# A change to a kernel

A Trainium2 kernel in raw Bass. Each change is traced through the code before it is run; then its result is given, and at the end why.

## The inputs

From the reference program:

~~~python
D_MODEL = 1024
BATCH = 1
SEQ = 512
DEPTH = 1
DEC_BATCH = 8
DEC_SEQ = 8
PAST_LEN = 4096
PAGE_SIZE = 128
EPS = 1e-6
D_FF = ((8 * D_MODEL // 3 + 127) // 128) * 128
GLA_WIDTH = D_MODEL // 2
GLA_HEADS = 4
GLA_DV = GLA_WIDTH // GLA_HEADS
GLA_DK = GLA_DV // 2
GLA_QK_WIDTH = GLA_HEADS * GLA_DK
GLA_GATE_RANK = 16
GLA_TAU = 16.0
GLA_CHUNK = 16
S5_WIDTH = D_MODEL - GLA_WIDTH
S5_P = 16
S5_GROUPS = S5_WIDTH // S5_P
S5_N = 64
S5_DT_MIN = 0.001
S5_DT_MAX = 0.1
MIX_WIDTH = GLA_WIDTH + S5_WIDTH
CROSS_HEADS = 4
CROSS_DH = D_MODEL // CROSS_HEADS
MEM_LEN = 256
IN_SIZES = (GLA_QK_WIDTH, GLA_QK_WIDTH, GLA_WIDTH, GLA_GATE_RANK, GLA_WIDTH, S5_WIDTH)
IN_WIDTH = sum(IN_SIZES)
SPLIT_POINTS = tuple(int(s) for s in np.cumsum(IN_SIZES)[:-1])
kernel_name = "hymba_gla_s5_macaron_decode_step"
~~~

The reference program's inputs, by name, type and shape:

~~~text
x_prompt: float32 [1, 512, 1024]
x_sample: float32 [8, 8, 1024]
state_gla: float32 [1, 8, 4, 64, 128]
state_s5_re: float32 [1, 8, 32, 64]
state_s5_im: float32 [1, 8, 32, 64]
cache_mem_k: float32 [1, 8, 256, 4, 256]
cache_mem_v: float32 [1, 8, 256, 4, 256]
mem_prompt: float32 [1, 256, 1024]
g_ffn1: float32 [1, 1024]
w_ffn1_gu: float32 [1, 1024, 5632]
w_ffn1_down: float32 [1, 2816, 1024]
g_mix: float32 [1, 1024]
w_in: float32 [1, 1024, 2064]
w_gla_gate: float32 [1, 16, 256]
b_gla_gate: float32 [1, 256]
g_gla_out: float32 [1, 128]
s5_lambda_re: float32 [1, 32, 64]
s5_lambda_im: float32 [1, 32, 64]
s5_log_dt: float32 [1, 32]
s5_b_re: float32 [1, 32, 64, 16]
s5_b_im: float32 [1, 32, 64, 16]
s5_c_re: float32 [1, 32, 16, 64]
s5_c_im: float32 [1, 32, 16, 64]
s5_d: float32 [1, 32, 16]
s5_w_glu: float32 [1, 32, 16, 16]
s5_b_glu: float32 [1, 32, 16]
w_out: float32 [1, 1024, 1024]
g_cross: float32 [1, 1024]
g_mem: float32 [1, 1024]
w_cq: float32 [1, 1024, 1024]
w_ckv: float32 [1, 1024, 2048]
w_co: float32 [1, 1024, 1024]
g_ffn2: float32 [1, 1024]
w_ffn2_gu: float32 [1, 1024, 5632]
w_ffn2_down: float32 [1, 2816, 1024]
g_final: float32 [1024]
~~~

## The kernel

This version passes the check below. Parts that the changes do not touch are left out, as marked.

~~~python
import math
from contextlib import ExitStack
import concourse.bass as bass
from concourse import mybir
F32 = mybir.dt.float32
F32R = mybir.dt.float32r
I32 = mybir.dt.int32
ALU = mybir.AluOpType
ACT = mybir.ActivationFunctionType
AX = mybir.AxisListType.X
P = 128
D = 1024
KD = D // P
TP, NB, BT = 512, 8, 8
TS = NB * BT
T = TP + TS
TH = T // 2
NT = (T + P - 1) // P
F = 2816
FT = F // P
FGROUPS = (8, 8, 6)
# ... lines 22 to 27 left out
G, N5, P5 = 32, 64, 16
L5 = 8
# ... lines 30 to 38 left out
MW = 10752
# ... lines 40 to 42 left out
def hymba_kernel(nc, A, O, consts):
    with ExitStack() as ctx:
# ... lines 45 to 50 left out
        def S(name):
            if name not in sems:
                sems[name] = ctx.enter_context(nc.semaphore(name))
            return sems[name]
# ... lines 55 to 65 left out
        xh = sb("xh", [P, KD, T], F32R)
        xl = sb("xl", [P, KD, T], F32R)
# ... lines 68 to 74 left out
        sq = sb("sq", [P, 2, T])
# ... lines 76 to 80 left out
        AR = sb("AR", [P, 16 * T + MW])
        PR = AR[:, 0:16 * T].rearrange("p (f t) -> p f t", t=T)
        MM = AR[:, 16 * T:16 * T + MW]
        def view(base, at, *dims):
            n = 1
            for d in dims:
                n *= d
            v = base[:, at:at + n]
            if len(dims) == 1:
                return v
            names = "abcd"[:len(dims)]
            return v.rearrange(f"p ({' '.join(names)}) -> p {' '.join(names)}",
                               **{k: d for k, d in zip(names[1:], dims[1:])})
        PS = ctx.enter_context(nc.psum_tensor("PS", [P, 8, 512], F32))
        def bank(b, *dims, at=0, rows=P):
            n = 1
            for d in dims:
                n *= d
            v = PS[0:rows, :, :].rearrange("p b n -> p (b n)")[:, b * 512 + at:b * 512 + at + n]
            if len(dims) == 1:
                return v
            names = "abcd"[:len(dims)]
            return v.rearrange(f"p ({' '.join(names)}) -> p {' '.join(names)}",
                               **{k: d for k, d in zip(names[1:], dims[1:])})
        zb = gua[:, 1:3, :]
        QP = view(Hs, 0, 2, T)
        KS = PR[:, 6:8, :]
        TOT = {1: zb, 2: gs.rearrange("p (f n) -> p f n", f=2), 4: view(MM, 10384, 2, T // 4), 8: view(MM, 8896, 2, T // 8),
# ... lines 109 to 128 left out
        CA = view(MM, 0, G, L5 + 1, P5)
        tc = view(MM, 4608, G, C5P)
        sg = view(MM, 6656, G, C5P)
        sm = view(cst, C_SCAN, 15, G)
        x0 = view(MM, 9776, NB, G)
        s1 = view(MM, 10032, NB, G)
# ... lines 135 to 137 left out
        bU, bV, BV, Bb = (view(AR, 512 * i, G, P5) for i in range(4))
        cU, cV = (view(AR, 2048 + 512 * i, G, P5) for i in range(2))
        pr, pi = (view(AR, 3072 + 288 * i, G, L5 + 1) for i in range(2))
        prr, pir = (view(AR, 3648 + 256 * i, G, L5) for i in range(2))
        x0s = view(AR, 4160, NB, G)
        dd = AR[0:P5, 4416:4416 + G]
        prep = AR[:, 4448:5120]
        WT = view(AR, 5120, G, L5, P5)
# ... lines 146 to 173 left out
        PT = view(AR, 8 * T, H, 2, TP)
        KB = [view(Hs, 2048 * i, 2, D) for i in range(4)]
        KB += [view(Xs, 4096, 2, D), view(Xs, 6144, 2, D), KB[0], KB[1]]
        VB = [KB[2], KB[3], KB[4], KB[5], view(MM, 0, 2, D), view(MM, 2048, 2, D), view(AR, 2048, 2, D), KB[4]]
        KBT = [[view(Hs, 8192, 2, M), view(Hs, 8704, 2, M), view(AR, 8704, 2, M), view(MM, 10240, 2, M)],
               [view(Xs, 2048 + 512 * i, 2, M) for i in range(4)]]
        pp = view(Xs, 0, H, M)
        att = view(Xs, 1024, 16)
        os = view(Xs, 1040, 2, M)
        attd = view(Xs, 1552, 16)
        ppd = view(Xs, 8192, 2, M)
        qz = view(MM, 8192, KD, NB, 4 * BT)
        PTz = view(AR, 0, 2, H, NB, 4 * BT)
# ... lines 187 to 193 stand in the diff
        kept = [view(acc, 0, 2, TH), view(cst, C_SCAN + 15 * G, 2, TH)]
        sum3 = view(MM, 10240, HK, P)
        sums124 = bank(4, 3, HK * P)
        e1, e2, e4, e5 = (sq[:, i // 2, i % 2 * TH:i % 2 * TH + TH] for i in range(4))
        A11, A12, S1, S2, S4, A22, S3 = range(7)
        def operand(v, j, low):
            if j >= A22:
                return (xl if low else xh)[:, 0:HK, TH + P * (j - A22):TH + P * (j - A22 + 1)]
            return view(ARr, 16 * T + 1024 * (5 * (v % 2) + j) + 512 * low, HK, P)
# ... lines 203 to 212 left out
        groups = []
# ... lines 214 to 241 left out
        FIRST_UNIT = [0]
# ... lines 243 to 249 left out
        def after(v):
# ... lines 251 to 268 left out
        x_hi, x_lo = S("x_hi"), S("x_lo")
        acc_zero = S("acc_zero")
        ss, rt, r_ready = S("ss"), S("rt"), S("r_ready")
        g_scaled, g_act, hid, hid_hi, hid_lo = (S(n) for n in (
            "g_scaled", "g_act", "hid", "hid_hi", "hid_lo"))
        gla_out, s5_out, kv_out = S("gla_out"), S("s5_out"), S("kv_out")
# ... lines 275 to 281 stand in the diff
            return 3 * r if r <= 4 else 12 + 2 * (r - 4)
        block = ctx.enter_context(nc.Block())
        class Mark:
            def __init__(self, eng):
                self.eng, self.n = eng, {}
            def __call__(self, ins, name, by=1):
                ins.then_inc(S(name), by)
# ... lines 289 to 293 left out
        def _(e):
# ... lines 295 to 297 left out
            def parameters(i):
                with nc.allow_non_contiguous_dma(reason="16-column rows of w_in, small parameters"):
                    if i == 1:
# ... lines 301 to 303 left out
                        e.dma_start(sm[:, 0, :], A["s5_log_dt"].broadcast_to([P, G])).then_inc(S("d_s5"), 16)
# ... lines 305 to 356 left out
            for n in range(4, groups[W_O]["n0"] + 4):
# ... lines 358 to 371 left out
                if 0 <= s0 < L5:
                    e.wait_ge(S("tt_zero"), 1)
                    e.wait_ge(S("dve_points"), POINT["ktd_ok"])
                    for s in (s0, s0 + 1):
                        e.dma_start(TT[P5 * s:P5 * s + P5, :, P5 * s:P], Kt[:, :, 0:P - P5 * s]).then_inc(S("tt_in"), 16)
                if n == groups[KV]["n0"] + 5:
# ... lines 378 to 380 left out
                    e.wait_ge(S("dve_points"), POINT["s1o_ok"])
# ... lines 382 to 411 left out
        def _(e):
# ... lines 413 to 417 left out
            def sums(m):
# ... lines 419 to 423 left out
                for k in range(KD - 1 if m == 4 else KD):
# ... lines 425 to 427 left out
                    e.tensor_tensor(acc[:, 0:T], acc[:, 0:T], sq[:, k % 2, :], ALU.add).then_inc(acc_ready, 1)
            mark = Mark(e)
            TTT, TSC = e.tensor_tensor, e.tensor_scalar
            def own(ins):
                mark(ins, "pool_own")
            def point(ins, value):
                ins.then_inc(S("pool_points"), 1)
                e.wait_ge(S("pool_points"), value)
            def mul(o, a, b):
                own(TTT(o, a, b, ALU.mult))
# ... lines 438 to 453 left out
            def times(o_r, o_i, a_r, a_i, b_r, b_i, u, v):
                mul(u, a_r, b_r)
                mul(v, a_i, b_i)
                own(TTT(o_r, u, v, ALU.subtract))
                mul(u, a_r, b_i)
                mul(v, a_i, b_r)
                own(TTT(o_i, u, v, ALU.add))
            def one_col(t, j):
                return t[:, :, j:j + 1].rearrange("p g a -> p (g a)")
            def wide(t, n):
                return t[:, :, None].broadcast_to([P, G, n])
            def s5_chain():
                dt, dr, th, mag, r8, sn, cs, lr, li, t0, t1, t2, fr, fi = (sm[:, i, :] for i in range(14))
                e.wait_ge(S("prep_in"), 4)
# ... lines 468 to 491 left out
            def s5_parameters():
                dt, dr, th, mag, r8, sn, cs, lr, li, t0, t1, t2, fr, fi = (sm[:, i, :] for i in range(14))
# ... lines 494 to 507 left out
                for w in (1, 2, 4):
                    times(pr[:, :, w + 1:2 * w + 1], pi[:, :, w + 1:2 * w + 1], pr[:, :, 1:w + 1], pi[:, :, 1:w + 1],
                          pr[:, :, w:w + 1].broadcast_to([P, G, w]), pi[:, :, w:w + 1].broadcast_to([P, G, w]),
                          view(prep, 0, G, w), view(prep, 256, G, w))
                for d, src in ((prr, pr), (pir, pi)):
                    own(e.tensor_copy(d, src[:, :, 0:L5][:, :, ::-1]))
                e.wait_ge(S("d_s5"), 16 * 12)
                own(TSC(bV[0:64], bV[0:64], -1.0, None, ALU.mult))
                tb = view(prep, 0, G, P5)
                mul(Bb, bU, wide(fr, P5))
                mul(tb, bV, wide(fi, P5))
                own(TTT(Bb, Bb, tb, ALU.add))
# ... lines 520 to 540 stand in the diff
                    times(t0, t1, cs, sn, cs, sn, t2, dr)
                    mul(t2, t0, t0)
                    mul(dr, t1, t1)
                    own(TTT(t2, t2, dr, ALU.add))
# ... lines 545 to 568 stand in the diff
                    e.wait_ge(S("hi_ok"), 4 * v + 1)
                    TTT(operands(v, A11, 2, 1), raw[:, n % 4, :].rearrange("p (s x) -> p s x", s=2),
                        operands(v, A11, 2, 0).bitcast(F32), ALU.subtract).then_inc(S("lo_a"), 1)
                    e.wait_ge(S("hi_ok"), 4 * v + 4)
                    TTT(operand(v, A22, 1), raw[:, (n + 1) % 4, 512:1024].rearrange("p (k n) -> p k n", k=HK),
                        operand(v, A22, 0).bitcast(F32), ALU.subtract).then_inc(S("lo_a"), 1)
            plain_lows(0)
            s5_chain()
            plain_lows(1)
            e.wait_ge(S("pr_done"), 7 * FIRST_FFN2)
# ... lines 579 to 587 stand in the diff
            point(TSC(PR[:, 4:6, :], PR[:, 4:6, :], DK ** -0.5, None, ALU.mult), POINT["q_ok"])
            e.wait_ge(S("cst_in"), 48)
            e.wait_ge(S("u2_ok"), 3)
            e.wait_ge(S("u2_a"), 2)
            point(TTT(keep5, sm[:, 4, :][:, :, None].broadcast_to([P, G, C5P]),
                chunk_keep[:, None, :].broadcast_to([P, G, C5P]), ALU.mult), POINT["keep_ok"])
            e.wait_ge(S("d_ok"), 5)
            e.memset(wglu, 0.0).then_inc(S("tt_zero"), 1)
            e.wait_ge(S("dve_points"), POINT["scan_ok"])
            mark(e.memset(XS[:, :, 0:1], 0.0), "xs_ends")
            mark(e.tensor_copy(XS[:, :, C5P:C5], x0.rearrange("p b g -> p g b")), "xs_ends")
# ... lines 599 to 601 left out
            e.wait_ge(S("pe_points"), POINT["s1_mm"])
# ... lines 603 to 607 left out
            for c in range(4):
                e.tensor_copy(qz[:, :, c::4, BT * c:BT * c + BT],
                              qT[:, :, TP:T].rearrange("p f (b t) -> p f b t", b=NB)[:, :, c::4, :]).then_inc(S("qz_ok"), 1)
            e.wait_ge(S("qz_ok"), 4)
            e.wait_ge(S("s_mm"), 4)
            e.memset(PTz, 0.0).then_inc(S("pool_points"), 1)
# ... lines 614 to 618 left out
        def _(e):
# ... lines 620 to 622 left out
            def dense(n, par, K, xa, xb, width=TH, parts=2, ready=None, inside=None, each=None, ahead=False):
                e.wait_ge(w_lo, seq(n) + 3)
                if not ahead:
                    e.wait_ge(ps_free, seq(n) + 1)
                b0 = 6 if ahead else 2 * par
                last = None
                for i in range(K):
                    k = i
                    if ready:
                        e.wait_ge(ready[0], ready[1] + i + 1)
                    for wi, (w, x) in enumerate(((wh, xa), (wh, xb), (wl, xa))):
                        for j in range(parts):
                            last = mm(bank(b0 + j, width), w[:, par, k * P:(k + 1) * P],
                                      x[:, k, j * width:(j + 1) * width],
                                      start=(i == 0 and wi == 0), stop=(i == K - 1 and wi == 2))
                    if inside and i == inside[1]:
                        inside[0]()
                    if each:
                        each(i)
                last.then_inc(mm_done, 1)
# ... lines 643 to 692 left out
            def s5_turn():
                e.wait_ge(S("d_s5"), 16 * 12)
                for j in range(4):
                    last = e.transpose(bank(5, P, at=j * P), nat[:, j, :], ident)
                last.then_inc(S("pe_points"), 1)
                e.wait_ge(S("x0n_in"), 64)
                for j in range(2):
                    e.transpose(bank(6, P, at=j * P), x0n[:, j, :], ident)
# ... lines 701 to 708 stand in the diff
                    for j in range(4):
                        last = e.transpose(bank(4 + r % 2, P, at=j * P), WT[:, 4 * r + j, :, :].rearrange("p s q -> p (s q)"), ident)
                    last.then_inc(S("win_mm"), 1)
                    if r == 1:
                        for i in range(8):
                            for q in range(4):
                                g = 8 * q + i
                                last = mm(PS[32 * q:32 * q + P5, 6 + i // 4, (i % 4) * P:(i % 4 + 1) * P], Bb[:, g, :],
                                          CA[:, g, 0:L5, :].rearrange("p j q -> p (j q)"), skip_group_check=True)
                        last.then_inc(S("pe_points"), 1)
            def product(v, j, b, x_h, x_l, begins=True):
                for k in range(HK):
# ... lines 721 to 724 left out
            def unit(v):
                n, first, U = units[v], v in FIRST_UNIT, u_bank(v)
# ... lines 727 to 729 left out
                if v == 0:
                    e.wait_ge(S("prep_in"), 4)
# ... lines 732 to 741 left out
                e.wait_ge(S("t1_lo"), base + HK)
                product(v, S1, 2, tok_h[:, :, 0, :], tok_l[:, :, 0, :])
                product(v, A12, 1, xh[:, hi, lo_t], xl[:, hi, lo_t])
                e.wait_ge(S("t_lo"), base + HK)
# ... lines 746 to 754 left out
            def seven_group(i, within=None, each=None):
# ... lines 756 to 758 left out
                for b in range(KD):
# ... lines 760 to 763 left out
                    dense(groups[gi]["n0"] + b, b % 2, groups[gi]["K"], yh, yl, ready=(hid_lo, groups[gi - 1]["f0"]) if b == 0 else None,
                          each=each if b == KD - 1 else None)
                    if within and b == 3:
                        within()
            dense(0, 0, KD, xh, xl, ready=(x_lo, 0), each=turn_next)
            e.wait_ge(x_ev[0], 4)
            e.wait_ge(x_ev[1], 4)
            dense(1, 1, KD, xh, xl)
# ... lines 772 to 779 stand in the diff
            dense_group(4, xh, xl)
            dense_group(5, yh, yl, ready=(hid_lo, groups[4]["f0"]))
            s5_matrices()
            def gate_rank(k0):
                if k0 == 0:
                    e.wait_ge(S("dve_points"), POINT["wzg_ok"])
# ... lines 786 to 794 left out
            def turn_u(s):
                if s == 0:
                    e.wait_ge(ps_free, seq(groups[W_IN]["n0"]) + 6)
                    e.wait_ge(S("dve_points"), POINT["zg_ok"])
# ... lines 799 to 803 left out
            def turn_u2(r):
                if r == 0:
                    e.wait_ge(S("ut_ok"), L5 // 2)
                    e.wait_ge(S("ut_v"), L5 // 2)
# ... lines 808 to 830 left out
            def s5_outputs(r):
                if r == 0:
                    e.wait_ge(S("tt_in"), 16 * L5)
# ... lines 834 to 846 left out
            def turn_z(s):
                if s == 0:
                    e.wait_ge(S("dve_points"), POINT["s1_ok"])
# ... lines 850 to 858 left out
            def turn_v(j):
                if j == 0:
                    e.wait_ge(ps_free, seq(groups[W_IN + 1]["n0"]) + 6)
                    e.wait_ge(S("dve_points"), POINT["s1o_ok"])
# ... lines 863 to 872 left out
            def glu(f):
                if f == 0:
                    e.wait_ge(S("zt_ok"), L5 // 2)
                    e.wait_ge(S("zt_a"), L5 // 2)
# ... lines 877 to 924 left out
            def level(r):
                if r == 0:
                    e.wait_ge(S("pool_points"), POINT["q_ok"])
# ... lines 928 to 930 left out
                else:
                    e.wait_ge(S("dve_points"), POINT["qp_ok"])
# ... lines 933 to 990 left out
            def decode_outputs():
# ... lines 992 to 996 left out
                e.wait_ge(S("dve_points"), POINT["qm_ok"])
# ... lines 998 to 1249 left out
        def _(e):
            mark = Mark(e)
            def conv(n):
                if n >= len(blocks) or n in sevens:
                    return
                K = blocks[n][0]["K"]
                e.wait_ge(raw_in[n % 4], 16 * (n // 4 + 1))
                e.wait_ge(mm_done, seq(n) + 1)
                e.activation(wh[:, n % 2, 0:K * P], raw[:, n % 4, 0:K * P], ACT.Copy).then_inc(w_hi, 1)
            def group(gi, body, hook=None):
                g = groups[gi]
                for i in range(g["n"]):
                    n = g["n0"] + i
                    if hook and i == 0 and gi:
                        hook()
                    if n != 1:
                        conv(n + 2)
                    if n == 0:
                        hook()
                        conv(3)
                    body(i // 2, n, i % 2)
            def norm_in(m, i, par):
# ... lines 1272 to 1274 left out
                if m == 1 and k == 0:
                    e.wait_ge(S("prep_in"), 10)
# ... lines 1277 to 1279 left out
                e.activation(sq[:, par, :], chunk(h, k), ACT.Square).then_inc(sq_ready, 1)
# ... lines 1281 to 1287 left out
            def high_gate(v):
                e.wait_ge(raw_in[units[v] % 4], 16 * (units[v] // 4 + 1))
                if v >= 2:
                    e.wait_ge(S("pr_done"), 7 * v - 11)
                e.activation(operands(v, A11, 2, 0), raw[:, units[v] % 4, :].rearrange("p (s x) -> p s x", s=2),
                             ACT.Copy).then_inc(S("hi_ok"), 1)
            def high_sums(v):
                e.wait_ge(S("sum_ok"), 4 * v + 4)
                if v >= 2:
                    e.wait_ge(S("pr_done"), 7 * v - 9)
                e.activation(operands(v, S1, 3, 0), sums124, ACT.Copy).then_inc(S("hi_ok"), 1)
            def high_last(v):
# ... lines 1300 to 1305 left out
                e.activation(operand(v, S3, 0), sum3, ACT.Copy).then_inc(S("hi_ok"), 1)
# ... lines 1307 to 1311 left out
            def tokens_high(k, base=0):
                kk = k % HK
                if k < HK:
                    e.wait_ge(S("t_sum"), base + kk + 1)
                    e.activation(tok_h[:, kk, 0, :], tok_f[:, kk, 0, :], ACT.Copy).then_inc(S("t_hi"), 1)
                else:
                    e.wait_ge(S("t_sum"), base + HK + 3 * kk + 3)
                    e.activation(tok_h[:, kk, 1:4, :], tok_f[:, kk, 1:4, :], ACT.Copy).then_inc(S("t_hi"), 1)
# ... lines 1320 to 1342 left out
            def hidden(i, n, par, g):
                if par == 0:
                    e.wait_ge(g_scaled, i + (g["f0"] + 1))
                    e.activation(act[:], gs[:], ACT.Silu).then_inc(g_act, 1)
                else:
                    e.wait_ge(hid, i + (g["f0"] + 1))
                    e.activation(chunk(yh, i), us[:], ACT.Copy).then_inc(hid_hi, 1)
            def second_half_high():
                e.wait_ge(S("kept_ok"), 2)
                for i in range(2):
                    e.activation(xh[:, 2 * i:2 * i + 2, TH:T], kept[i], ACT.Copy).then_inc(S("kept_ok"), 1)
            def seven_group(i):
                for v in range(FIRST_UNIT[i], FIRST_UNIT[i + 1]):
                    unit(v)
                hidden_high(v)
                g = groups[groups.index(seven_groups[i]) + 1]
                for b in range(KD):
# ... lines 1360 to 1367 stand in the diff
                        if b == KD - 1:
                            mark(e.activation(mst[:, 5:6], eps[:], ACT.Sqrt), "act_own")
                        e.wait_ge(ps_free, seq(n) + 3)
                        norm_in(4, b // 2, b % 2)
            def row_squares(j):
                w = min(P, T - j * P)
# ... lines 1374 to 1388 left out
            e.wait_ge(S("prep_in"), 1)
            for k in range(KD):
                xt = bank(2 + 2 * (k % 3), T)
                e.wait_ge(S("x_tr"), k + 1)
                e.activation(xh[:, k, :], xt, ACT.Copy, scale=gains[:, G_FFN1, k:k + 1]).then_inc(x_hi, 1)
# ... lines 1394 to 1408 left out
            for k in range(HK):
                gained(k, G_FFN1)
            e.wait_ge(S("xg_ok"), HK)
            for i in range(2):
                e.activation(kept[i], xg[:, 2 * i:2 * i + 2, TH:T], ACT.Copy).then_inc(S("kept_ok"), 1)
            hidden(0, 0, 0, groups[0])
            for k in range(HK):
                tokens_high(k)
            hidden(0, 1, 1, groups[0])
            conv(4)
            tokens_high(4)
            hidden(1, 2, 0, groups[0])
# ... lines 1421 to 1432 stand in the diff
            seven_group(1)
            group(4, lambda i, n, par: hidden(i, n, par, groups[4]))
            def norm1(i, n, par):
                e.wait_ge(ps_free, seq(n) + 3)
                norm_in(1, i, par)
            group(5, norm1)
# ... lines 1439 to 1449 left out
            def swap(half):
                gg = slice(16 * half, 16 * half + 16)
                e.wait_ge(S("dve_points"), POINT["scan_ok"])
                e.activation(zin[0:64, gg, :], zz[64:128, gg, :], ACT.Copy).then_inc(S("swap_a"), 1)
            def gelu(r):
                e.wait_ge(S("y_mm"), r + 1)
                for t in range(2):
                    e.activation(Y2[:, 4 * t:4 * t + 4, 64 * r:64 * r + 64].rearrange("p t (g q) -> p g t q", g=4),
                                 bank(4 + r % 4, 4, L5, P5, rows=C5)[:, :, 4 * t:4 * t + 4, :], ACT.Gelu_apprx_tanh).then_inc(S("y_g"), 1)
            def beside(b):
                if b == 4:
                    e.wait_ge(S("tt_in"), 16 * L5)
                    for s in range(0, L5, 2):
                        e.wait_ge(S("ut_mm"), s + 1)
                        e.activation(UT[:, :, s, :], bank(4 + s % 4, G, P5, rows=C5), ACT.Copy).then_inc(S("ut_ok"), 1)
# ... lines 1465 to 1482 left out
                elif b == 9:
                    e.wait_ge(S("pe_points"), POINT["z_mm"])
# ... lines 1485 to 1490 left out
                elif b in (10, 11):
                    e.wait_ge(S("dve_points"), POINT["s1_ok"])
                    for r in range(4 * b - 40, 4 * b - 36):
                        gelu(r)
                elif b == 12:
                    e.wait_ge(S("y_mm"), 8)
                    e.dma_start(mnat, A["mem_prompt"][0].rearrange("(j p) d -> p j d", p=P)).then_inc(S("mem_in"), 16)
                    for s, tiles, part in ((0, (), ()), (2, (0, 1), ()), (4, (2, 3), (0,)), (6, (4,), (1,))):
                        e.wait_ge(S("zt_mm"), s + 1)
                        e.activation(zT[:, :, s::L5], bank(4, 4, C5), ACT.Copy).then_inc(S("zt_a"), 1)
# ... lines 1501 to 1508 left out
                elif b == 13:
# ... lines 1510 to 1512 left out
                    e.wait_ge(S("dve_points"), POINT["sp_ok"])
# ... lines 1514 to 1522 left out
                elif b == 14:
                    for q in range(KD):
                        e.wait_ge(S("memt_mm"), q + 1)
                        e.activation(mh[:, q, :], bank(4 + q % 4, M), ACT.Copy, scale=gains[:, G_MEM, q:q + 1]).then_inc(S("memx_hi"), 1)
                        if q == 3:
                            e.wait_ge(S("mix_ok"), 4)
                            e.activation(zb, zt, ACT.Exp, scale=1.0 / TAU).then_inc(S("a_ok"), 1)
# ... lines 1530 to 1539 left out
            def gated(i):
# ... lines 1541 to 1557 left out
                elif i == 12:
                    e.wait_ge(S("dve_points"), POINT["oms_ok"])
# ... lines 1560 to 1580 left out
            def norm2(i, n, par):
# ... lines 1582 to 1584 left out
                if k == 4:
                    e.wait_ge(S("snew_ok"), 2 * NB)
# ... lines 1587 to 1671 left out
            e.wait_ge(S("t_lo"), 2 * HK)
# ... lines 1673 to 1691 left out
        def _(e):
            mark = Mark(e)
            TTT, TSC, STT, CP = e.tensor_tensor, e.tensor_scalar, e.scalar_tensor_tensor, e.tensor_copy
            def own(ins):
                mark(ins, "dve_own")
            def point(ins, value):
                ins.then_inc(S("dve_points"), 1)
                e.wait_ge(S("dve_points"), value)
            def conv(n):
                if n >= len(blocks) or n in sevens:
                    return
                K = blocks[n][0]["K"]
                e.wait_ge(w_hi, seq(n) + 1)
                TTT(wl[:, n % 2, 0:K * P], raw[:, n % 4, 0:K * P], wh[:, n % 2, 0:K * P].bitcast(F32), ALU.subtract).then_inc(w_lo, 1)
            def group(gi, body, hook=None, after=None):
                g = groups[gi]
                for i in range(g["n"]):
                    n = g["n0"] + i
                    if hook and i == 0:
                        if not gi:
                            conv(2)
                        hook()
                        if gi:
                            conv(n + 2)
                    e.wait_ge(mm_done, seq(n) + 3)
                    body(i // 2, n, i % 2)
                    if n == 0:
                        conv(3)
                    elif not (hook and i == 0) and n != 1:
                        conv(n + 2)
                    if after:
                        after(i // 2, n, i % 2)
# ... lines 1724 to 1727 left out
            def norm_in(m, i, par):
                k = i * 2 + par
                if m < 4:
                    e.wait_ge(x_hi, i * 2 + (8 * m + par + 1))
                    STT(chunk(xl, k), chunk(h, k), gains[:, gain_of[m], bass.ds(k, 1)], chunk(xh, k).bitcast(F32),
                        ALU.mult, ALU.subtract).then_inc(x_lo, 1)
# ... lines 1734 to 1740 left out
            def rms(m):
                if m == 0:
# ... lines 1743 to 1746 left out
                    for j in range(NT):
                        w = min(P, T - j * P)
                        TSC(xdiag[0:w, j * P:j * P + w], ident[0:w, 0:w], roots[0:w, j:j + 1], float(D), ALU.mult, ALU.mult).then_inc(S("xdiag_ok"), 1)
# ... lines 1750 to 1754 left out
            def down(g):
                def body(i, n, par):
                    k = i * 2 + par
                    hk = chunk(h, k)
                    STT(two(hk), halves(2 * par), 0.5 if g["half"] else 1.0, two(hk), ALU.mult, ALU.add).then_inc(ps_free, 1)
                return body
            def normed(g):
                def after(i, n, par):
                    e.wait_ge(ps_free, seq(n) + 3)
                    norm_in(g["norm"], i, par)
                return after if g["norm"] is not None else None
            def down_group(gi, hook=None):
                group(gi, down(groups[gi]), hook=hook, after=normed(groups[gi]))
            def raw_half(n, a):
                return raw[:, n % 4, 512 * a:512 * a + 512]
            def sum_of(j, v):
                g, u = units[v], units[v] + 1
                if j == S1:
                    e.wait_ge(raw_in[g % 4], 16 * (g // 4 + 1))
                    e.wait_ge(raw_in[u % 4], 16 * (u // 4 + 1))
                    if v:
                        e.wait_ge(S("lo_s"), 2 * v - 1)
                    ins = TTT(bank(4, 512), raw_half(u, 0), raw_half(u, 1), ALU.add)
                elif j == S2:
                    e.wait_ge(S("sum_ok"), 4 * v + 1)
                    ins = TTT(bank(5, 512), bank(4, 512), raw_half(g, 0), ALU.add)
                elif j == S3:
                    if v:
                        e.wait_ge(S("lo_s"), 2 * v)
                    ins = TTT(view(MM, 10240, 512), raw_half(g, 0), raw_half(u, 0), ALU.add)
                else:
                    e.wait_ge(S("sum_ok"), 4 * v + 2)
                    ins = TTT(bank(6, 512), bank(5, 512), raw_half(g, 1), ALU.add)
                ins.then_inc(S("sum_ok"), 1)
            def low_sums(v):
                e.wait_ge(S("hi_ok"), 4 * v + 2)
                TTT(operands(v, S1, 3, 1), sums124, operands(v, S1, 3, 0).bitcast(F32), ALU.subtract).then_inc(S("lo_s"), 1)
            def low_last(v):
                e.wait_ge(S("hi_ok"), 4 * v + 3)
                TTT(operand(v, S3, 1), sum3, operand(v, S3, 0).bitcast(F32), ALU.subtract).then_inc(S("lo_s"), 1)
            def tokens_low(k, base=0):
                kk = k % HK
                e.wait_ge(S("t_hi"), base + k + 1)
                if k < HK:
                    TTT(tok_l[:, kk, 0, :], tok_f[:, kk, 0, :], tok_hf[:, kk, 0, :], ALU.subtract).then_inc(S("t1_lo"), 1)
                else:
                    TTT(tok_l[:, kk, 1:4, :], tok_f[:, kk, 1:4, :], tok_hf[:, kk, 1:4, :], ALU.subtract).then_inc(S("t_lo"), 1)
            def token_sums(k, which=G_FFN1):
# ... lines 1803 to 1805 left out
                if k < HK:
                    e.wait_ge(S("xg_ok"), k + (1 if which == G_FFN1 else HK + 1))
                    TTT(tok_f[:, k, 0, :], xg[:, k, 0:TH], xg[:, k, TH:T], ALU.subtract).then_inc(S("t_sum"), 1)
# ... lines 1809 to 1813 left out
            def finish(v):
                e.wait_ge(S("pr_done"), 7 * v + 7)
                e.wait_ge(S("e_ok"), 4 * v + 4)
                TTT(two(us[:]), two(sq[:, 1, :]), bank(u_bank(v), TH)[:, None, :].broadcast_to([P, 2, TH]), ALU.subtract).then_inc(S("c_ok"), 1)
# ... lines 1818 to 1821 left out
            def hidden_low(v):
# ... lines 1823 to 1825 left out
                TTT(yl[:, f, :], us[:], yh[:, f, :].bitcast(F32), ALU.subtract).then_inc(hid_lo, 1)
            def unit(v):
# ... lines 1828 to 1844 left out
                TTT(two(gs[:]), two(sq[:, 0, :]), halves(1), ALU.add).then_inc(S("c_ok"), 1)
                e.wait_ge(S("c_ok"), 2 * v + 1)
                TTT(gs[:], gs[:], R[:], ALU.mult).then_inc(g_scaled, 1)
            def hidden(i, n, par, g):
                if par == 0:
                    TTT(two(gs[:]), halves(6 if n == 2 else 0), two(R[:]), ALU.mult).then_inc(g_scaled, 1)
                    e.wait_ge(g_scaled, i + (g["f0"] + 1))
                    e.sem_inc(ps_free, 1)
                else:
                    TTT(two(us[:]), halves(2), two(R[:]), ALU.mult).then_inc(ps_free, 1)
                    e.wait_ge(ps_free, seq(n) + 3)
                    e.wait_ge(g_act, i + (g["f0"] + 1))
                    TTT(us[:], us[:], act[:], ALU.mult).then_inc(hid, 1)
            def second_half_low():
                e.wait_ge(S("kept_ok"), 4)
                for i in range(2):
                    TTT(xl[:, 2 * i:2 * i + 2, TH:T], kept[i], xh[:, 2 * i:2 * i + 2, TH:T].bitcast(F32), ALU.subtract).then_inc(S("kept_ok"), 1)
            def plain_low(i, n, par, g):
                if par:
                    e.wait_ge(hid, i + (g["f0"] + 1))
                    e.wait_ge(hid_hi, i + (g["f0"] + 1))
                    TTT(chunk(yl, i), us[:], chunk(yh, i).bitcast(F32), ALU.subtract).then_inc(hid_lo, 1)
            def seven_group(i, within=None):
# ... lines 1868 to 1872 left out
                for b in range(KD):
                    n = g["n0"] + b
                    e.wait_ge(mm_done, seq(n) + 3)
                    STT(two(h[:, b, :]), halves(2 * (b % 2)), 0.5, two(h[:, b, :]), ALU.mult, ALU.add).then_inc(ps_free, 1)
                    if n == len(blocks) - 1:
                        e.wait_ge(ps_free, seq(n) + 3)
# ... lines 1879 to 1889 stand in the diff
                        within()
            def parameters_turned():
                e.wait_ge(S("lam_mm"), 2)
                mark(CP(sm[:, 7:9, :], bank(4, 2, G)), "prep_in")
                own(TTT(sm[:, 12:14, :], sm[:, 7:9, :], sm[:, 7:9, :], ALU.mult))
# ... lines 1895 to 1900 stand in the diff
                mark(CP(cU[0:64], cc[0:64]), "prep_in")
                mark(TSC(cU[64:128], cc[64:128], -1.0, None, ALU.mult), "prep_in")
                mark(TSC(cV[0:64], cc[64:128], -1.0, None, ALU.mult), "prep_in")
                mark(TSC(cV[64:128], cc[0:64], -1.0, None, ALU.mult), "prep_in")
                e.wait_ge(S("pe_points"), POINT["x0_mm"])
                mark(CP(x0, bank(6, NB, G)), "prep_in")
                mark(CP(x0s, bank(6, NB, G, at=256)), "prep_in")
            e.sem_inc(w_lo, 2)
            e.sem_inc(mm_done, 2)
            e.sem_inc(ps_free, 2)
            e.wait_ge(S("lam_mm"), 1)
            mark(CP(gains[:, G_FFN1, :], bank(1, KD)), "prep_in")
            for k in range(KD):
# ... lines 1914 to 1917 left out
                STT(xl[:, k, :], h[:, k, :] if k % 2 == 0 else xt, gains[:, G_FFN1, k:k + 1], xh[:, k, :].bitcast(F32),
                    ALU.mult, ALU.subtract).then_inc(x_lo, 1)
                if k % 2:
                    CP(h[:, k, :], xt).then_inc(x_ev[1], 1)
                if k == 0:
                    conv(0)
                if k == 6:
# ... lines 1925 to 1931 stand in the diff
                    conv(n + 3 if n == 0 else n + 2)
                if n == 0:
                    for k in range(HK):
                        token_sums(k)
# ... lines 1936 to 1957 stand in the diff
            e.wait_ge(S("pe_points"), POINT["kt_mm"])
            e.wait_ge(S("win_a"), 4)
            for q in range(4):
                mark(CP(Kt[:, 8 * q:8 * q + 8, :], PS[32 * q:32 * q + P5, 6:8, :].rearrange("p b (i j) -> p (b i) j", j=P)), "s5_v")
            own(TTT(ktmp, ident[0:P5, None, 0:P5].broadcast_to([P5, G, P5]), dd[:, :, None].broadcast_to([P5, G, P5]), ALU.mult))
            point(TTT(Kt[:, :, 0:P5], Kt[:, :, 0:P5], ktmp, ALU.add), POINT["ktd_ok"])
            e.wait_ge(S("wzg_in"), 16)
            point(TTT(wzg, wzg, gains[:, G_MIX, :][:, :, None].broadcast_to([P, KD, RANK]), ALU.mult), POINT["wzg_ok"])
            def proj(f0, scales):
                def body(i, n, par):
                    f = i * 2 + (f0 + par)
                    TTT(two(chunk(PR, f)), halves(2 * par), two(R[:]), ALU.mult).then_inc(ps_free, 1)
# ... lines 1970 to 1972 left out
            def rotate(r):
                n = min(G, 7 * r + 7) - 7 * r
                gg = slice(7 * r, 7 * r + n)
# ... lines 1976 to 1982 left out
            def rotate_back(half):
                gg = slice(16 * half, 16 * half + 16)
# ... lines 1985 to 1994 left out
            def beside(b):
                if b == 3:
                    e.wait_ge(S("cst_in"), 48)
                    e.wait_ge(S("pe_points"), POINT["zg_mm"])
                    point(TTT(two(zg), PS[:, 6:8, 0:TH], two(R[:]), ALU.mult), POINT["zg_ok"])
                elif b == 4:
                    e.wait_ge(S("tt_in"), 16 * L5)
                    for s in range(1, L5, 2):
                        e.wait_ge(S("ut_mm"), s + 1)
                        CP(UT[:, :, s, :], bank(4 + s % 4, G, P5, rows=C5)).then_inc(S("ut_v"), 1)
# ... lines 2005 to 2009 left out
                elif b == 6:
                    e.wait_ge(S("pool_points"), POINT["tables_ok"])
# ... lines 2012 to 2016 left out
                elif b == 8:
                    rotate(4)
                    fl = "p g c -> p (g c)"
                    e.wait_ge(S("pool_points"), POINT["keep_ok"])
# ... lines 2021 to 2023 left out
                elif b == 10:
                    rotate_back(1)
                    own(TTT(sm[:, 14, :], one_col(zz, C5P - 1), one_col(zin, C5P - 1), ALU.subtract))
                    e.sem_inc(S("dve_points"), 1)
# ... lines 2028 to 2030 left out
                elif b == 12:
                    e.wait_ge(S("pe_points"), POINT["s1_mm"])
# ... lines 2033 to 2052 left out
                elif b == 14:
                    for k in range(KD):
                        e.wait_ge(S("memx_hi"), k + 1)
                        STT(ml[:, k, :], bank(4 + k % 4, M), gains[:, G_MEM, k:k + 1], mh[:, k, :].bitcast(F32),
                            ALU.mult, ALU.subtract).then_inc(S("memx_lo"), 1)
                        if k == 3:
                            e.wait_ge(S("a_ok"), 1)
                            e.wait_ge(S("pool_points"), POINT["q_ok"])
                            TTT(QP, q, zb, ALU.mult).then_inc(S("dve_points"), 1)
# ... lines 2062 to 2064 left out
            def advance(r):
# ... lines 2066 to 2070 left out
                TTT(to_q, to_q, TOT[hs][:, :, 0:2 * n:2][:, :, :, None].broadcast_to([P, 2, n, hs]), ALU.mult).then_inc(S("lev_g"), 1)
                TTT(to_k, to_k, TOT[hs][:, :, 1:2 * n:2][:, :, :, None].broadcast_to([P, 2, n, hs]), ALU.mult).then_inc(S("lev_g"), 1)
# ... lines 2073 to 2096 left out
            def chunk_states(f):
                e.wait_ge(S("kv_mm"), f + 1)
                for c in range(NCH):
                    part = PS[:, (1 + 2 * (c % 2), 6 + c % 2)[f], (c // 2) * DV:(c // 2 + 1) * DV]
                    if c == 0:
                        ins = CP(Sall[:, f, 1, :], part)
                    else:
                        e.wait_ge(S("st_ok"), NCH * f + c)
                        ins = STT(Sall[:, f, c + 1, :], Sall[:, f, c, :], TOT[64][:, f, c:c + 1], part, ALU.mult, ALU.add)
                    ins.then_inc(S("st_ok"), 1)
# ... lines 2107 to 2121 left out
            def split_mix(m):
                hd = (0, 2, 1, 3)[m]
                e.wait_ge(S("mix_hi"), 5 + m)
                TTT(yl[:, hd, :], og[:, hd, :], yh[:, hd, :].bitcast(F32), ALU.subtract).then_inc(S("mix_ok"), 1)
# ... lines 2126 to 2168 left out
            def sample_states(k):
                e.wait_ge(S("pe_points"), POINT["kvs_mm"])
# ... lines 2171 to 2186 left out
            def proj(f0):
                def body(i, n, par):
                    f = i * 2 + (f0 + par)
                    TTT(two(chunk(PR, f)), halves(2 * par), two(R[:]), ALU.mult).then_inc(ps_free, 1)
# ... lines 2191 to 2202 left out
            def prompt_probs(r):
# ... lines 2204 to 2207 left out
                e.sem_inc(S("p_ok"), 1)
# ... lines 2209 to 2219 left out
            def decode_turned(c):
                e.wait_ge(S("pt_mm"), TURNS["decode"][c])
                e.wait_ge(S("pool_points"), POINT["ptz_zero"])
                for q in range(4):
                    own(CP(PTz[:, :, :, 4 * c + q, BT * q:BT * q + BT], bank(2, 2, H, 4, BT)[:, :, :, q, :]))
                e.sem_inc(S("pt_ok"), 1)
# ... lines 2226 to 2356 left out
~~~

## The check

Each version is built for the chip and then run in the instruction-level simulator with its race detector on. The run must end, and the outputs must be finite and agree with the reference within bounds. A version can fail by a data race, a semaphore race, a deadlock, NaN or inf, wrong values, a read of memory that it has not written, or a refusal by the build. The simulator fills memory that was never written with NaN and refuses most reads of bytes that still belong to an earlier tile. The race detector takes semaphore waits and drains, with what follows from them, as order. Queue order serves between TensorE's matmuls and transposes, except in the row-tile case below; on another engine it does not order a compute instruction's write after an earlier compute instruction's read, whatever the distance. It also counts as data races, when nothing orders them, two engines on one PSUM bank and 32-partition quadrant, reads included; two matmuls from different row tiles of one tiling mode into one bank and quadrant; and two Pool instructions in which different Q7 cores both read or both write the same 16 partitions, the cores being counted from each operand's start partition. A wait on an engine's compute instruction covers its earlier compute instructions. Most reads of SBUF or PSUM bytes last written under another tensor's name are refused, padding included.

## Change 1, to the kernel above

~~~diff
--- before.py
+++ after.py
@@ -187,7 +187,7 @@
         ROWS = dict(prompt=(1, 2, 4, 5), decode=(3, 6))
         EXPS = dict(prompt=(4, 8, 13, 17), decode=(9, 18))
         TURNS = dict(prompt=(1, 2, 3, 5), decode=(4, 6))
-        HK, PLAIN = KD // 2, {(1, 0): 3, (2, 0): 2, (1, 2): FGROUPS[2]}
+        HK, PLAIN = KD // 2, {(1, 0): 4, (2, 0): 2, (1, 2): FGROUPS[2]}
         xg = view(MM, 7168, HK, T)
         tok_h, tok_l = view(ARr, 0, HK, 4, TH), view(ARr, 8 * T, HK, 4, TH)
         tok_hf, tok_f = tok_h.bitcast(F32), view(AR, 8 * T, HK, 4, TH)
@@ -275,7 +275,7 @@
         y_out = S("y_out")
         POINT = {name: i + 1 for names in (
             ("c_mm", "x0_mm", "kt_mm", "zg_mm", "z_mm", "s1_mm", "kvs_mm"),
-            ("wt_ok", "ca_ok", "tables_ok", "q_ok", "keep_ok", "ptz_zero"),
+            ("bb_ok", "tables_ok", "q_ok", "keep_ok", "ptz_zero"),
             ("ktd_ok", "wzg_ok", "zg_ok", "scan_ok", "s1_ok", "sp_ok", "s1o_ok", "qp_ok", "qm_ok", "oms_ok"))
             for i, name in enumerate(names)}
         def level_count(r):
@@ -520,21 +520,8 @@
                 mul(BV, bV, wide(fr, P5))
                 mul(tb, bU, wide(fi, P5))
                 own(TTT(BV, BV, tb, ALU.subtract))
-                for out, U, V, p_r, p_i, n in ((WT, Bb, BV, prr, pir, L5), (CA, cU, cV, pr, pi, L5 + 1)):
-                    if out is CA:
-                        e.wait_ge(S("prep_in"), 10)
-                    for g in range(0, G, 4):
-                        gg = slice(g, g + 4)
-                        tv = view(AR, 0, 4, n, P5)
-                        def over_j(t):
-                            return t[:, gg, None, :].broadcast_to([P, 4, n, P5])
-                        def over_q(t):
-                            return t[:, gg, :][:, :, :, None].broadcast_to([P, 4, n, P5])
-                        mul(out[:, gg], over_j(U), over_q(p_r))
-                        mul(tv, over_j(V), over_q(p_i))
-                        own(TTT(out[:, gg], out[:, gg], tv, ALU.add))
-                    e.sem_inc(S("pool_points"), 1)
-            def s5_tables(widths, tmp_u, tmp_v):
+                e.sem_inc(S("pool_points"), 1)
+            def s5_tables():
                 dt, dr, th, mag, r8, sn, cs, lr, li, t0, t1, t2, fr, fi = (sm[:, i, :] for i in range(14))
                 a8r, a8i = one_col(pr, 8), one_col(pi, 8)
                 def double():
@@ -545,24 +532,25 @@
                     own(TSC(t2, t2, -0.5, 1.5, ALU.mult, ALU.add))
                     mul(cs, t0, t2)
                     mul(sn, t1, t2)
-                if widths[0] == 1:
-                    t8 = view(prep, 0, NB, G)
-                    mul(s1, x0, a8r[:, None, :].broadcast_to([P, NB, G]))
-                    mul(t8, x0s, a8i[:, None, :].broadcast_to([P, NB, G]))
-                    own(TTT(s1[0:64], s1[0:64], t8[0:64], ALU.subtract))
-                    own(TTT(s1[64:128], s1[64:128], t8[64:128], ALU.add))
-                    for _ in range(3):
-                        double()
-                    own(e.memset(tc[:, :, 0:1], 1.0))
-                    own(e.memset(sg[:, :, 0:1], 0.0))
-                for w in widths:
-                    times(tc[:, :, w:2 * w], sg[:, :, w:2 * w], tc[:, :, 0:w], sg[:, :, 0:w], wide(cs, w), wide(sn, w),
-                          view(tmp_u, 0, G, w), view(tmp_v, 0, G, w))
+                e.wait_ge(S("prep_in"), 10)
+                t8 = view(prep, 0, NB, G)
+                mul(s1, x0, a8r[:, None, :].broadcast_to([P, NB, G]))
+                mul(t8, x0s, a8i[:, None, :].broadcast_to([P, NB, G]))
+                own(TTT(s1[0:64], s1[0:64], t8[0:64], ALU.subtract))
+                own(TTT(s1[64:128], s1[64:128], t8[64:128], ALU.add))
+                for _ in range(3):
+                    double()
+                own(e.memset(tc[:, :, 0:1], 1.0))
+                own(e.memset(sg[:, :, 0:1], 0.0))
+                for w in (1, 2, 4, 8, 16, 32):
+                    ng = min(G, 512 // w)
+                    for gg in (slice(g, g + ng) for g in range(0, G, ng)):
+                        times(tc[:, gg, w:2 * w], sg[:, gg, w:2 * w], tc[:, gg, 0:w], sg[:, gg, 0:w], wide(cs, w)[:, gg], wide(sn, w)[:, gg],
+                              view(AR, 0, ng, w), view(AR, 512, ng, w))
                     if w < 32:
                         double()
-                if widths[-1] == 32:
-                    own(TSC(sg[64:128], sg[64:128], -1.0, None, ALU.mult))
-                    e.sem_inc(S("pool_points"), 1)
+                own(TSC(sg[64:128], sg[64:128], -1.0, None, ALU.mult))
+                e.sem_inc(S("pool_points"), 1)
             def plain_lows(i):
                 for v in range(FIRST_UNIT[i], FIRST_UNIT[i + 1]):
                     n = units[v]
@@ -579,9 +567,8 @@
             e.memset(wgate, 0.0).then_inc(s_const, 1)
             s5_parameters()
             e.wait_ge(S("kept_ok"), 6)
+            s5_tables()
             sums(1)
-            e.wait_ge(hid_lo, FT)
-            s5_tables((1, 2, 4, 8, 16, 32), sq.rearrange("p i t -> p (i t)"), zb.rearrange("p i t -> p (i t)"))
             e.wait_ge(mm_done, seq(groups[W_IN]["n0"]) + 2)
             e.memset(TT, 0.0).then_inc(S("tt_zero"), 1)
             e.wait_ge(ps_free, seq(groups[W_IN]["n0"]) + 8)
@@ -701,8 +688,7 @@
                     last = e.transpose(bank(6, P, at=256 + j * P), x0sn[:, j, :], ident)
                 last.then_inc(S("pe_points"), 1)
             def s5_matrices():
-                e.wait_ge(S("pool_points"), POINT["wt_ok"])
-                e.wait_ge(S("pool_points"), POINT["ca_ok"])
+                e.wait_ge(S("s5_mat"), 24)
                 for r in range(8):
                     if r >= 2:
                         e.wait_ge(S(("win_a", "s5_v")[r % 2]), r // 2)
@@ -772,8 +758,8 @@
             dense(2, 0, KD, xh, xl, inside=(spread_roots, 0), ahead=True)
             dense(3, 1, KD, xh, xl)
             parameters_turn()
-            dense(4, 0, KD, xh, xl)
-            dense(5, 1, KD, xh, xl)
+            for n in range(4, 8):
+                dense(n, n % 2, KD, xh, xl)
             seven_group(0)
             seven_group(1, within=s5_turn)
             e.wait_ge(S("kept_ok"), 6)
@@ -1360,8 +1346,11 @@
                     n = g["n0"] + b
                     if b < KD - 2 or i in (1, 4):
                         conv(n + 2)
-                    else:
-                        (high_gate, high_sums)[b - KD + 2](v + 1)
+                    if i in (0, 2, 3):
+                        if b == KD - 3:
+                            high_gate(v + 1)
+                        elif b == KD - 2:
+                            high_sums(v + 1)
                     if i == 1 and b == 2:
                         second_half_high()
                     if i == 4:
@@ -1421,12 +1410,16 @@
             conv(5)
             tokens_high(5)
             hidden(1, 3, 1, groups[0])
+            conv(6)
             tokens_high(6)
+            hidden(2, 4, 0, groups[0])
+            conv(7)
+            tokens_high(7)
+            hidden(2, 5, 1, groups[0])
             high_gate(0)
-            hidden(2, 4, 0, groups[0])
-            tokens_high(7)
+            hidden(3, 6, 0, groups[0])
             high_sums(0)
-            hidden(2, 5, 1, groups[0])
+            hidden(3, 7, 1, groups[0])
             e.wait_ge(S("t_lo"), HK)
             e.wait_ge(S("lam_mm"), 2)
             seven_group(0)
@@ -1879,11 +1872,12 @@
                         TSC(yy[:, b, :], h[:, b, :], gains[:, G_FINAL, b:b + 1], None, ALU.mult).then_inc(S("yy_v"), 1)
                     if b < KD - 2 or i in (1, 4):
                         conv(n + 2)
-                    elif b == KD - 2:
-                        for j in (S1, S2, S3, S4):
-                            sum_of(j, v + 1)
-                    else:
-                        low_sums(v + 1)
+                    if i in (0, 2, 3):
+                        if b == KD - 3:
+                            for j in (S1, S2, S3, S4):
+                                sum_of(j, v + 1)
+                        elif b == KD - 2:
+                            low_sums(v + 1)
                     if i == 1 and b == 2:
                         second_half_low()
                     if within and b == 4:
@@ -1895,6 +1889,33 @@
                 own(TTT(sm[:, 14, :], sm[:, 12, :], sm[:, 13, :], ALU.add))
                 mark(e.reciprocal(sm[:, 14, :], sm[:, 14, :]), "prep_in")
                 mark(CP(gains[:, 1:, :].rearrange("p i k -> p (i k)"), bank(7, 5 * KD, at=KD)), "prep_in")
+            def matrix_step(o):
+                out, U, V, p_r, p_i, n = ((WT, Bb, BV, prr, pir, L5), (CA, cU, cV, pr, pi, L5 + 1))[o // 12]
+                gg = slice(8 * (o // 3 % 4), 8 * (o // 3 % 4) + 8)
+                tv = bank(4, 8, n, P5)
+                def over_j(t):
+                    return t[:, gg, None, :].broadcast_to([P, 8, n, P5])
+                def over_q(t):
+                    return t[:, gg, :][:, :, :, None].broadcast_to([P, 8, n, P5])
+                if o == 0:
+                    e.wait_ge(S("pool_points"), POINT["bb_ok"])
+                e.wait_ge(S("s5_mat"), o)
+                if o % 3 == 0:
+                    ins = TTT(out[:, gg], over_j(U), over_q(p_r), ALU.mult)
+                elif o % 3 == 1:
+                    ins = TTT(tv, over_j(V), over_q(p_i), ALU.mult)
+                else:
+                    ins = TTT(out[:, gg], out[:, gg], tv, ALU.add)
+                ins.then_inc(S("s5_mat"), 1)
+            def third_group(i, n, par):
+                plain_low(i, n, par, groups[4])
+                matrix_step(3 * i + par)
+                if par:
+                    matrix_step(3 * i + 2)
+            def third_down(i, n, par):
+                normed(groups[5])(i, n, par)
+                if 2 * i + par < 6:
+                    matrix_step(18 + 2 * i + par)
             def s5_turned():
                 e.wait_ge(S("pe_points"), POINT["c_mm"])
                 cc = bank(5, G, P5)
@@ -1925,7 +1946,7 @@
                     conv(1)
             conv(2)
             rms(0)
-            for n in range(6):
+            for n in range(8):
                 e.wait_ge(mm_done, seq(n) + 3)
                 hidden(n // 2, n, n % 2, groups[0])
                 if n != 1:
@@ -1936,22 +1957,22 @@
                 elif n == 1:
                     for k in range(HK):
                         tokens_low(k)
-                else:
+                elif n < 6:
                     tokens_low(n + 2)
-                if n == 5:
+                elif n == 7:
                     low_sums(0)
                 plain_low(n // 2, n, n % 2, groups[0])
                 if 0 < n < 5:
                     token_sums(n + 3)
                 if n == 3:
                     parameters_turned()
-                elif n == 4:
+                elif n == 6:
                     for j in (S1, S2, S3, S4):
                         sum_of(j, 0)
             seven_group(0)
             seven_group(1, within=s5_turned)
-            group(4, lambda i, n, par: hidden(i, n, par, groups[4]), after=lambda i, n, par: plain_low(i, n, par, groups[4]))
-            down_group(5)
+            group(4, lambda i, n, par: hidden(i, n, par, groups[4]), after=third_group)
+            group(5, down(groups[5]), after=third_down)
             for r in range(1, 8, 2):
                 e.wait_ge(S("win_mm"), r + 1)
                 mark(CP(Win[:, 4 * r:4 * r + 4, :], bank(5, 4, P)), "s5_v")
~~~

### Trace

1. The hunks, in order.
- `PLAIN[(1, 0)]` goes from 3 to 4: FFN1 group 0 has eight plain blocks and four seven-product units instead of six and five.
- `POINT` for Pool drops `wt_ok` and `ca_ok` and gains `bb_ok`.
- Pool stops building WT and CA. `s5_tables` takes its temporaries in AR 0..1024, waits on `prep_in`, and moves ahead of `sums(1)`; the `hid_lo` wait goes.
- PE `s5_matrices` waits on `s5_mat` >= 24; the plain dense calls run over n = 4..7.
- ACT and DVE `seven_group`: next-unit preparation moves from b = 6, 7 to b = 5, 6, for i in (0, 2, 3).
- The ACT prologue has two more hidden blocks.
- DVE gains `matrix_step`, `third_group` and `third_down`, with scratch in banks 4 to 6.
- The DVE prologue runs eight blocks.

2. Pool points. The increments are: `s5_parameters` end = 1 (`bb_ok`), `s5_tables` end = 2 (`tables_ok`), `point(... "q_ok")` = 3, `keep_ok` = 4, the PTz memset = 5 (`ptz_zero`). Names and order agree. `point` waits for the value it names, so a value named too high would have hung there; no offset exists.

3. Step count of `matrix_step`. Group 4 has six f-tiles, so `third_group` gives 0; 1, 2; then 3; 4, 5; and for i = 5: 15; 16, 17. `third_down` gives 18 + (0..5) = 18..23. Each step waits `s5_mat` >= o and adds one, so the last leaves 24, exactly what PE awaits. Only DVE increments it. Each add, `out + tv`, therefore follows both products, and the next write of `tv` follows the add.

4. Scratch size. `bank(4, 8, n, P5)`: n = 8 gives 1024 floats, banks 4 and 5; n = 9 gives 1152, so 128 columns of bank 6. Who else is there? PE's `dense` in groups 4 and 5 uses `b0 = 2 * par`, banks 0..3. `s5_turn` put C in bank 5 and x0 in bank 6; DVE waits `c_mm` and `x0_mm` in `s5_turned` and copies both itself before group 4. PE next touches bank 4 in `s5_matrices`, behind 24. The add reads one PSUM operand, `tv`, with `out` in SBUF, within VectorE's limit of one PSUM tensor input stated in the Trainium skill's PSUM page. The write is fp32. Views have three free dims, as on Pool before.

5. Inputs of the steps. Bb, BV, pr, pi, prr, pir are written by Pool before `bb_ok`, which step 0 awaits. cU and cV come from DVE with `mark` in `s5_turned`, under `seven_group(1)`; step 12 is the first reader, many waited instructions later. PE reads Bb through Pool -> `bb_ok` -> DVE -> `s5_mat`, a complete chain.

6. Are WT and CA bytes free? WT is AR 5120..9216, over the tokens; CA is MM 0..4608, over even-unit operands. DVE's `finish(v)` waits `pr_done` 7v + 7 for the last unit, and Pool waited `pr_done` 7 * `FIRST_FFN2` before `bb_ok`. For i = 1 nothing of a next unit is prepared now or before. Both regions are dead.

7. `s5_tables` temporaries: AR 0..512 is bU, 512..1024 is bV. Does anything still read them? Bb and BV are finished earlier on Pool with `own`; `matrix_step` reads Bb (1536) and BV (1024), above the scratch. Widths: w = 1, ng = 32, 32 floats; w = 16, ng = 32, 512 floats; w = 32, ng = 16, 512 floats, two passes. Nothing reaches 1024. For w = 32, both slices read columns 0..32 and write 32..64, so the split is harmless.

8. `prep_in` >= 10. DVE marks: FFN1 gains 1; lambda copy 2; reciprocal 3; other gains 4; cU and cV 8; x0 and x0s 10. Thus x0 and x0s are written before s1 reads them. These marks occur in `seven_group(1)`, which does not await the tables, so no cycle. The tables, MM 4608..8704, now start before `sums(1)`; that space held odd-unit operands, finished by the Pool wait above.

9. The removed `hid_lo` wait stood before the tables, which used sq and zb as scratch; neither is used now. Could the AR scratch still be written when `proj` writes PR at AR 0? `sums(1)` follows the tables on Pool, its `acc_ready` feeds the norm whose R `proj` multiplies by. The ss and rt lines are left out, but R cannot exist without that sum; a wait on a Pool compute instruction covers Pool's earlier compute instructions.

10. Prologue on ACT and DVE. Token sums 4..7 come at n = 1..4; ACT splits tokens 4, 5, 6, 7 before hidden blocks 2, 3, 4, 5; `tokens_low(n + 2)` at n = 2..5 reads 4..7. At n = 6 DVE issues `sum_of`, which waits for raw 8 and 9 (count 48, slots 0 and 1). Their previous blocks 4 and 5 were converted at n = 2 and 3. ACT runs `high_sums(0)` before `hidden(3, 7, 1)`; DVE's `low_sums(0)` at n = 7 needs it and precedes `plain_low(7)`, which needs that hidden. `g_act` for n = 7 comes from `hidden(3, 6, 0)`, before `high_sums`. No cycle. `conv(8)` returns, because block 8 belongs to a unit.

11. Preparation at b = 5 and 6, n0 = 16: raw 24 replaces block 20, converted by DVE at b = 2; raw 25 replaces 21, at b = 3. Both are loadable by b = 5. `high_gate(4)` wants `pr_done` 17 of 28; `high_sums(4)` wants 19. DVE sums at b = 5, ACT `high_sums` at 6, DVE `low_sums` at 6 awaiting `hi_ok` 4v + 2: consistent. PE is in banks 0..3 then.

12. Unit parity. First units become 0, 4, 12, 18, 26, all even, so FFN2's first operands sit at MM 0..5120 rather than 5120..10240. VB used MM 0..4096, but its PE reads feed the cross output that FFN2's norm depends on. xg (7168..9472) no longer lies under the first operands. The FFN2 prologue and `u_bank` are left out; no printed line conflicts.

13. Weighing. No certain fault appears. The riskiest new access is `tv` in banks 4 to 6 under live matmuls, closed by `b0 = ... 2 * par` and `e.wait_ge(S("s5_mat"), 24)`; next is the parity shift behind unseen lines. The forecast is a pass.

Verdict before the run: it passes the check (chance of passing: 76 in 100).

### Result

The version passed the check. It also gave the right result on a Trainium2 chip.

## Why change 1 passed

A near version read memory that it had not written, or went out of bounds:

~~~text
RuntimeError: Attempt to read data for sbuf tensor AR (id: 27) accessed memory that's potentially conflicting with
  - ARr (line 48, 
~~~

From that version to this one:

~~~diff
--- before.py
+++ after.py
@@ -533,4 +533,5 @@
                     mul(cs, t0, t2)
                     mul(sn, t1, t2)
+                e.wait_ge(S("prep_in"), 10)
                 t8 = view(prep, 0, NB, G)
                 mul(s1, x0, a8r[:, None, :].broadcast_to([P, NB, G]))
~~~

The weakest place is the first work in `s5_tables`. `mul(s1, x0, ...)` reads MM 9776..10032 and `mul(t8, x0s, ...)` reads AR 4160..4416. DVE writes both as the last two `prep_in` marks of `s5_turned`, under `seven_group(1)`. Until then those bytes hold data written under `ARr`: `operand` places the S4 low half of odd units at MM 9728..10240, and unit 11 is the last one of FFN1; `tok_h` covers `ARr` 0..4608.

In the passing kernel, Pool waited in the CA branch, `if out is CA: e.wait_ge(S("prep_in"), 10)`, before it reached the tables. The change moves CA to DVE and deletes that branch, so the wait must stand again in `s5_tables`. It does: `e.wait_ge(S("prep_in"), 10)` comes before `t8`, and ten is the count after `x0s`.

The near version differs only by lacking this line, and a read of `AR` there met bytes last written as `ARr`. The message is cut off and does not name the instruction; likely it is the `x0` read, the first of the two. The deciding rule is the check's: most reads of bytes last written under another tensor's name are refused. The count comes from the code.

The trace in hindsight. The forecast was right. Step 8 decided it: it recounts `prep_in` to 10 and places `x0` and `x0s` before the `s1` product. It does not say that `ARr` data lay in those bytes beforehand, and step 13 names `tv` as the riskiest access instead.

One false statement, in step 8: of MM 4608..8704, "that space held odd-unit operands". Odd units start at MM 5120; 4608..5120 is the low half of S4 of even units. The Pool wait on `pr_done` covers both.

Steps 9 and 12 rested on left-out lines (`ss` and `rt`, the FFN2 prologue, `u_bank`). The result settles these doubts for this version: no race or wrong value arose from the parity shift or the AR scratch.

To carry over. When work moves from one engine to another, list every wait in the removed block and check which later reads on the old engine relied on it, above all where the buffer shares bytes with another tensor name.
